# overlapping windows of 64 rows at stride 32, copied per batch

A Trainium2 kernel in Tile, and a series of changes to it. Each change is traced through the code, then its result is given.

Each batch of `x` is 128 blocks of 32 rows, and window w of the output is block w (half 0) followed by block w + 1 (half 1). Twelve batches in `staged` go through six SBUF tiles on `ring_s`: loads bring in all 128 blocks, and stores write each block to its two half-windows, spilling one row into each neighbouring batch. The other 20 batches in `direct` are copied from DRAM to DRAM: `ring_r` writes windows 48 to 62, and `ring_d` writes the rest in half-window blocks of 16. The half-window blocks in `spoilt`, which receive a spilled row, are written by `ring_d` only after `st.wait_stored`, and `store_pair` orders the stores of the two adjacent staged batches. `ring_d` ends by waiting for the full count of `done`, `rest`, the `back` semaphores and `ended`.

## The reference

~~~python
import numpy as np
def setup_inputs():
    batch, length, dim = (32, 4096, 256)
    window_size = 64
    stride = 32
    return {'x': np.random.randn(batch, length, dim).astype(np.float32), 'window_size': window_size, 'stride': stride}
def reference(x: np.ndarray, window_size: int, stride: int) -> np.ndarray:
    batch, length, dim = x.shape
    n_windows = (length - window_size) // stride + 1
    result = np.zeros((batch, n_windows, window_size, dim), dtype=np.float32)
    for i in range(n_windows):
        start = i * stride
        result[:, i] = x[:, start:start + window_size].copy()
    return result
import numpy as _np_drawn
_drawn = setup_inputs
def setup_inputs():
    _np_drawn.random.seed(210685406)
    return _drawn()
~~~

## The kernel

This version passes the check below.

~~~python
from contextlib import ExitStack
import concourse.bass as bass
import concourse.tile as tile
from concourse import mybir
from concourse._compat import with_exitstack
DIRECT, IN, OUT = 32768, 16384, 16384
class Copier:
    def __init__(self, x, out, B, L, D, W, S, n_win):
        assert W == 2 * S and L % S == 0
        self.x, self.out = x, out
        self.B = B
        self.blk = S * D
        self.nb = L // S
        self.nw = n_win
    def xap(self, block, dims):
        return bass.AP(self.x.tensor, self.x.offset + block * self.blk, dims)
    def oap(self, half_window, dims):
        return bass.AP(self.out.tensor, self.out.offset + half_window * self.blk, dims)
    def windows(self, q, b, w0, n, half=None, piece=DIRECT):
        blk = self.blk
        row = [1, 2 * blk if half is None else blk]
        h = half or 0
        return q.dma_start(
            out=self.oap((b * self.nw + w0) * 2 + h, [[2 * blk, n], row]),
            in_=self.xap(b * self.nb + w0 + h, [[blk, n], row]),
            max_dma_last_dim=piece,
        )
    def load(self, q, t, b, c, rows):
        p, step, n, unit = rows
        return q.dma_start(
            out=t[p : p + (n - 1) * step + 1 : step, :],
            in_=self.xap(b * self.nb + c + p // unit, [[step // unit * self.blk, n], [1, self.blk]]),
            max_dma_last_dim=IN,
        )
    def store(self, q, t, b, c, rows, half):
        p, step, n, unit = rows
        w = b * self.nw + c + p // unit - half
        return q.dma_start(
            out=self.oap(2 * w + half, [[2 * step // unit * self.blk, n], [1, self.blk]]),
            in_=t[p : p + (n - 1) * step + 1 : step, :],
            max_dma_last_dim=OUT,
        )
class Staging:
    def __init__(self, c, tc, pool, dtype, items, bufs):
        self.c, self.items = c, items
        self.tiles = [pool.tile([128, c.blk], dtype, name=f"xb{i}") for i in range(bufs)]
        self.loaded = [tc.alloc_semaphore(f"loaded{i}") for i in range(bufs)]
        self.stored = [tc.alloc_semaphore(f"stored{i}") for i in range(bufs)]
        self.spilt = tc.alloc_semaphore("spilt")
        self.ended = tc.alloc_semaphore("ended")
        self.count = {sem: 0 for sem in (*self.loaded, *self.stored, self.spilt, self.ended)}
        self.after_load, self.after_store = {}, {}
    def issue(self, dma, sem):
        dma.then_inc(sem, 16)
        self.count[sem] += 16
    def load(self, q, g):
        i = g % len(self.tiles)
        b = self.items[g]
        if self.count[self.stored[i]]:
            q.wait_ge(self.stored[i], self.count[self.stored[i]])
        parts = [(k, 4, 32, 1) for k in range(4)] if g == 0 else [(0, 1, 128, 1)]
        for rows in parts:
            self.issue(self.c.load(q, self.tiles[i], b, 0, rows), self.loaded[i])
        self.after_load[g] = self.count[self.loaded[i]]
    def put(self, q, g, part, half, sem):
        k, n = part
        i = g % len(self.tiles)
        self.issue(self.c.store(q, self.tiles[i], self.items[g], 0, (k, n, 128 // n, 1), half), sem)
    def store(self, q, g):
        i = g % len(self.tiles)
        q.wait_ge(self.loaded[i], self.after_load[g])
        for half in (0, 1):
            n = 1 if (2 * g + half) % 4 == 3 else 2
            for k in range(n):
                self.put(q, g, (k, n), half, self.stored[i])
        self.after_store[g] = self.count[self.stored[i]]
    def store_pair(self, q, g):
        for k in (g, g + 1):
            q.wait_ge(self.loaded[k % len(self.tiles)], self.after_load[k])
        even, odd = (0, 2), (1, 2)
        for k, part, half in ((g, even, 1), (g, odd, 0), (g + 1, odd, 0), (g + 1, even, 1)):
            self.put(q, k, part, half, self.spilt)
        self.put(q, g, even, 0, self.ended)
        q.wait_ge(self.spilt, self.count[self.spilt])
        for k, part, half in ((g + 1, even, 0), (g, odd, 1), (g + 1, odd, 1)):
            self.put(q, k, part, half, self.ended)
    def wait_stored(self, q, g):
        if g in self.after_store:
            q.wait_ge(self.stored[g % len(self.tiles)], self.after_store[g])
        else:
            q.wait_ge(self.spilt, self.count[self.spilt])
    def run(self, q):
        bufs = len(self.tiles)
        for first in range(0, len(self.items), bufs):
            group = range(first, min(first + bufs, len(self.items)))
            for g in group:
                self.load(q, g)
            pair = group[-1] == len(self.items) - 1
            for g in group[:-2] if pair else group:
                self.store(q, g)
            if pair:
                self.store_pair(q, group[-2])
@with_exitstack
def kernel_body(
    ctx: ExitStack,
    tc: tile.TileContext,
    x: bass.AP,
    window_size: bass.AP,
    stride: bass.AP,
    out: bass.AP,
):
    nc = tc.nc
    W, S = int(window_size), int(stride)
    B, L, D = x.shape
    n_win = (L - W) // S + 1
    assert out.shape == (B, n_win, W, D)
    c = Copier(x, out, B, L, D, W, S, n_win)
    staged = [1, 4, 7, 10, 13, 16, 19, 22, 24, 26, B - 3, B - 2]
    place = {b: g for g, b in enumerate(staged)}
    direct = [b for b in range(B) if b not in staged]
    pool = ctx.enter_context(tc.tile_pool(name="xb", bufs=1))
    st = Staging(c, tc, pool, x.dtype, staged, 6)
    ring_d, ring_s, ring_r = nc.sync, nc.scalar, nc.gpsimd
    done = tc.alloc_semaphore("done")
    rest = tc.alloc_semaphore("rest")
    back = {i: tc.alloc_semaphore(f"back{i}") for i in (7, 11, 16, 17)}
    total = {done: 0, rest: 0, **dict.fromkeys(back.values(), 0)}
    def count(dma, sem):
        dma.then_inc(sem, 16)
        total[sem] += 16
    def blocks(part):
        for b, w, half in part:
            count(c.windows(ring_d, b, w, 16, half), done)
    def remainder(b, w, n, half=None, piece=DIRECT, sem=rest):
        count(c.windows(ring_r, b, w, n, half, piece), sem)
    first, last = 48, B - 1
    halves = [(b, w + (15 if w >= first else 0), half) for b in direct for w in range(0, 112, 16) for half in (0, 1)]
    spoilt = {(b + d, 0 if d > 0 else c.nw - 16, 0 if d > 0 else 1): g for b, g in place.items() for d in (1, -1) if b + d in direct}
    halves = [h for h in halves if h not in spoilt]
    spoilt = sorted(spoilt, key=spoilt.get)
    with tc.tile_critical():
        st.run(ring_s)
        pairs = iter([(first + d, half) for d in (0, 2) for half in (0, 1)])
        for i, b in enumerate(direct[:-1]):
            if i in (8, 9, 12, 13):
                w, half = next(pairs)
                remainder(last, w, 2, half, DIRECT // 2)
            if i == 4:
                remainder(last, first + 4, 11)
            remainder(b, first, 15, piece=DIRECT // 2 if i in (1, 3, 4, 15, 18) else DIRECT, sem=back.get(i, rest))
        ring_r.drain()
        blocks(halves[:1])
        ring_d.wait_ge(back[7], 16)
        blocks(halves[1:2])
        ring_d.wait_ge(back[11], 16)
        blocks(halves[2:3])
        ring_d.wait_ge(back[16], 16)
        blocks(halves[3:4])
        ring_d.wait_ge(back[17], 16)
        blocks(halves[4:])
        for h in spoilt:
            b = h[0] + (-1 if h[1] == 0 else 1)
            st.wait_stored(ring_d, place[b])
            blocks([h])
        total[st.ended] = st.count[st.ended]
        for sem, n in total.items():
            ring_d.wait_ge(sem, n)
_INS = ['x', 'window_size', 'stride']
_OUTS = [((32, 127, 64, 256), 'float32')]
_NUMBERS = {'window_size': 64, 'stride': 32}
def kernel(**inputs):
    import numpy as _np
    import concourse.bacc as _bacc
    import concourse.tile as _tile
    from concourse import mybir as _mybir
    from concourse.bass_utils import run_bass_kernel_spmd as _run
    nc = _bacc.Bacc("TRN2", target_bir_lowering=False, num_devices=1)
    arrays, args = {}, []
    for name in _INS:
        if name in _NUMBERS:
            args.append(_NUMBERS[name])
            continue
        a = _np.ascontiguousarray(inputs[name])
        if a.dtype.kind in "iu":
            a = a.astype(_np.int64)
        arrays[f"in_{name}_dram"] = a
        args.append(nc.dram_tensor(f"in_{name}_dram", a.shape, _mybir.dt.from_np(a.dtype), kind="ExternalInput").ap())
    for i, (shape, dtype) in enumerate(_OUTS):
        dt = _mybir.dt.from_np(_np.dtype(dtype))
        args.append(nc.dram_tensor(f"out_{i}_dram", shape, dt, kind="ExternalOutput").ap())
    with _tile.TileContext(nc) as tc:
        kernel_body(tc, *args)
    r = _run(nc, [arrays], core_ids=[0])
    got = tuple(r.results[0][f"out_{i}_dram"] for i in range(len(_OUTS)))
    return got[0]
~~~

## The check

Each version is built for the chip and then run in the instruction-level simulator with its race detector on. The run must end, and the outputs must be finite and agree with the reference within bounds. A version can fail by a data race (a PSUM bank conflict among them), a semaphore race, a deadlock, NaN or inf, wrong values, a read of memory that it has not written, or a refusal by the build. The simulator fills memory that was never written with NaN and refuses most reads of bytes that still belong to an earlier tile. Tile gives a tile its slot at its first write; tiles of one tag take their slots in the order in which the code first writes them, while other ready work may be reordered; a deadlock over slots is found when the kernel is built.

## Change 1, to the kernel above

~~~diff
--- before.py
+++ after.py
@@ -70,7 +70,7 @@
         i = g % len(self.tiles)
         q.wait_ge(self.loaded[i], self.after_load[g])
         for half in (0, 1):
-            n = 1 if (2 * g + half) % 4 == 3 else 2
+            n = 2 if (2 * g + half) % 4 < 2 else 1
             for k in range(n):
                 self.put(q, g, (k, n), half, self.stored[i])
         self.after_store[g] = self.count[self.stored[i]]
@@ -123,16 +123,16 @@
     ring_d, ring_s, ring_r = nc.sync, nc.scalar, nc.gpsimd
     done = tc.alloc_semaphore("done")
     rest = tc.alloc_semaphore("rest")
-    back = {i: tc.alloc_semaphore(f"back{i}") for i in (7, 11, 16, 17)}
-    total = {done: 0, rest: 0, **dict.fromkeys(back.values(), 0)}
+    back = tc.alloc_semaphore("back")
+    total = {done: 0, rest: 0, back: 0}
     def count(dma, sem):
         dma.then_inc(sem, 16)
         total[sem] += 16
     def blocks(part):
         for b, w, half in part:
             count(c.windows(ring_d, b, w, 16, half), done)
-    def remainder(b, w, n, half=None, piece=DIRECT, sem=rest):
-        count(c.windows(ring_r, b, w, n, half, piece), sem)
+    def remainder(i, b, w, n, half=None, piece=DIRECT):
+        count(c.windows(ring_r, b, w, n, half, piece), back if i == len(direct) - 4 and n == 15 else rest)
     first, last = 48, B - 1
     halves = [(b, w + (15 if w >= first else 0), half) for b in direct for w in range(0, 112, 16) for half in (0, 1)]
     spoilt = {(b + d, 0 if d > 0 else c.nw - 16, 0 if d > 0 else 1): g for b, g in place.items() for d in (1, -1) if b + d in direct}
@@ -142,22 +142,16 @@
         st.run(ring_s)
         pairs = iter([(first + d, half) for d in (0, 2) for half in (0, 1)])
         for i, b in enumerate(direct[:-1]):
-            if i in (8, 9, 12, 13):
+            if i in (12, 15, 17, 18):
                 w, half = next(pairs)
-                remainder(last, w, 2, half, DIRECT // 2)
-            if i == 4:
-                remainder(last, first + 4, 11)
-            remainder(b, first, 15, piece=DIRECT // 2 if i in (1, 3, 4, 15, 18) else DIRECT, sem=back.get(i, rest))
+                remainder(i, last, w, 2, half, DIRECT // 2)
+            if i == len(direct) - 2:
+                remainder(i, last, first + 4, 11)
+            remainder(i, b, first, 15, piece=DIRECT // 2 if i in (0, 1, 2, 7, 11, 15) else DIRECT)
         ring_r.drain()
         blocks(halves[:1])
-        ring_d.wait_ge(back[7], 16)
-        blocks(halves[1:2])
-        ring_d.wait_ge(back[11], 16)
-        blocks(halves[2:3])
-        ring_d.wait_ge(back[16], 16)
-        blocks(halves[3:4])
-        ring_d.wait_ge(back[17], 16)
-        blocks(halves[4:])
+        ring_d.wait_ge(back, 16)
+        blocks(halves[1:])
         for h in spoilt:
             b = h[0] + (-1 if h[1] == 0 else 1)
             st.wait_stored(ring_d, place[b])
~~~

The change replaces the four `back` semaphores by one, alters which staged stores are split in two, and moves the pieces of batch `last` and the half-size transfers to other turns of the `remainder` loop. Two things are to be checked: whether `back` receives exactly the one increment of 16 that `ring_d` awaits, and whether windows 48 to 62 of batch `last` are each written in both halves.

`direct` holds 20 batches, so the loop over `direct[:-1]` runs i from 0 to 18. `remainder` counts on `back` only under `i == len(direct) - 4 and n == 15`, which is i = 16. At that turn both `i in (12, 15, 17, 18)` and `i == len(direct) - 2` are false, so one transfer is issued, with n = 15. `back` gets one increment of 16, and `total` records it. `ring_r` waits for nothing inside the loop, so `ring_d.wait_ge(back, 16)` is met.

For batch 31, `pairs` yields (48, 0), (48, 1), (50, 0) and (50, 1), one at each of the four listed turns, each with n = 2. Windows 48 to 51 are written in both halves. At i = 18, `remainder(i, last, first + 4, 11)` writes windows 52 to 62 whole.

In `store`, the staged split becomes 4 transfers for even `g` and 2 for odd. With n = 2 the parts are the even and odd rows, with n = 1 all 128, so each half stores every row, and `self.after_store[g]` takes its value from `self.count`.

Verdict: it passes the check.

Result: the version passed the check.

## Change 2, on top of change 1

~~~diff
--- before.py
+++ after.py
@@ -123,35 +123,41 @@
     ring_d, ring_s, ring_r = nc.sync, nc.scalar, nc.gpsimd
     done = tc.alloc_semaphore("done")
     rest = tc.alloc_semaphore("rest")
-    back = tc.alloc_semaphore("back")
-    total = {done: 0, rest: 0, back: 0}
+    total = {done: 0, rest: 0}
     def count(dma, sem):
         dma.then_inc(sem, 16)
         total[sem] += 16
-    def blocks(part):
+    def blocks(part, piece=DIRECT):
         for b, w, half in part:
-            count(c.windows(ring_d, b, w, 16, half), done)
-    def remainder(i, b, w, n, half=None, piece=DIRECT):
-        count(c.windows(ring_r, b, w, n, half, piece), back if i == len(direct) - 4 and n == 15 else rest)
+            count(c.windows(ring_d, b, w, 16, half, piece), done)
     first, last = 48, B - 1
     halves = [(b, w + (15 if w >= first else 0), half) for b in direct for w in range(0, 112, 16) for half in (0, 1)]
     spoilt = {(b + d, 0 if d > 0 else c.nw - 16, 0 if d > 0 else 1): g for b, g in place.items() for d in (1, -1) if b + d in direct}
     halves = [h for h in halves if h not in spoilt]
     spoilt = sorted(spoilt, key=spoilt.get)
+    rows = [(b, first + r, 5, None) for b in direct[:-1] for r in (0, 5, 10)]
+    rows += [(last, first + r, n, None) for r, n in ((2, 5), (7, 5), (12, 3))]
+    odd = [(last, first + r, 1, half) for r in (0, 1) for half in (0, 1)]
+    drip, engine = [], 0
+    for i, part in enumerate(rows):
+        if engine == 4 and i >= len(rows) * (5 - len(odd)) // 6 and odd:
+            drip.append(odd.pop(0))
+            engine += 1
+        drip.append(part)
+        engine = (engine + part[2]) % 16
+    assert not odd
+    marks = [tc.alloc_semaphore(f"mark{i}") for i in range(len(drip) - 1)]
+    at = [len(halves) * (i + 1) // len(drip) for i in range(len(marks))]
+    total.update({sem: 0 for sem in marks})
     with tc.tile_critical():
         st.run(ring_s)
-        pairs = iter([(first + d, half) for d in (0, 2) for half in (0, 1)])
-        for i, b in enumerate(direct[:-1]):
-            if i in (12, 15, 17, 18):
-                w, half = next(pairs)
-                remainder(i, last, w, 2, half, DIRECT // 2)
-            if i == len(direct) - 2:
-                remainder(i, last, first + 4, 11)
-            remainder(i, b, first, 15, piece=DIRECT // 2 if i in (0, 1, 2, 7, 11, 15) else DIRECT)
+        for i, (b, w, n, half) in enumerate(drip):
+            if i:
+                ring_r.wait_ge(done, 16 * (len(halves) * i // len(drip)))
+            count(c.windows(ring_r, b, w, n, half), rest)
         ring_r.drain()
-        blocks(halves[:1])
-        ring_d.wait_ge(back, 16)
-        blocks(halves[1:])
+        for i, h in enumerate(halves):
+            blocks([h], DIRECT if i % 4 != 2 else DIRECT // 2)
         for h in spoilt:
             b = h[0] + (-1 if h[1] == 0 else 1)
             st.wait_stored(ring_d, place[b])
~~~

The change cuts the `ring_r` remainders into the short list `drip`, paces them by waits on `done`, and halves the piece size of every fourth `ring_d` block. Two things are to be checked: whether `drip` covers windows 48 to 62 of every direct batch, and whether each intermediate count of `done` that `ring_r` awaits is a sound wait while later blocks increment the same semaphore.

`rows` gives each of the 19 batches in `direct[:-1]` three entries of 5 windows, from 48, 53 and 58. Batch 31 gets windows 50 to 54, 55 to 59 and 60 to 62, and `odd` adds its windows 48 and 49 in each half, inserted at i = 20, 23, 42 and 45. `drip` has 64 entries and covers windows 48 to 62.

`halves` holds 280 − 22 = 258 blocks, all counted on `done`, and `ring_d` issues them with no wait between. Entry 1 runs `ring_r.wait_ge(done, 16 * (len(halves) * i // len(drip)))`, and 258 // 64 = 4 makes that 64. Each block has 16 rows on 16 engines, and each engine adds 1 when its own share lands. The Trainium skill's page "DMA: Bandwidth & Descriptors" states that later transfers on a shared semaphore can fill an earlier count. Eight engines through eight blocks also make 64.

So increments other than the first four blocks' satisfy the wait: a semaphore race. The wait guards no bytes, since `drip` and `halves` write different windows, so a chip would still copy correctly; the check fails it.

Verdict: it fails with a semaphore race.

Result: the version failed with a semaphore race.

~~~text
SemaphoreRace: Pool (I-140) waits for semaphore $114 done >= 64, which can be met by SP (I-266) (incremented it to 16), SP (I-267) (incremented it to 32), SP (I-268) (incremented it to 48), SP (I-269) (incremented it to 64) and also by SP (I-292) (incremented it to 432), SP (I-293) (incremented it to 448), SP (I-294) (incremented it to 464), SP (I-295) (incremented it to 480): on hardware the wait may pass after either.
~~~

## Change 3, on top of change 1

~~~diff
--- before.py
+++ after.py
@@ -140,14 +140,12 @@
     spoilt = sorted(spoilt, key=spoilt.get)
     with tc.tile_critical():
         st.run(ring_s)
-        pairs = iter([(first + d, half) for d in (0, 2) for half in (0, 1)])
         for i, b in enumerate(direct[:-1]):
-            if i in (12, 15, 17, 18):
-                w, half = next(pairs)
-                remainder(i, last, w, 2, half, DIRECT // 2)
+            if i in (12, 15):
+                remainder(i, last, first, 2, int(i > 12), DIRECT // 2)
             if i == len(direct) - 2:
-                remainder(i, last, first + 4, 11)
-            remainder(i, b, first, 15, piece=DIRECT // 2 if i in (0, 1, 2, 7, 11, 15) else DIRECT)
+                remainder(i, last, first + 2, 13)
+            remainder(i, b, first, 15, piece=DIRECT // 2 if i in (0, 1, 2, 6) else DIRECT)
         ring_r.drain()
         blocks(halves[:1])
         ring_d.wait_ge(back, 16)
~~~

The change cuts the half-window transfers of batch `last` from four to two, those of windows 48 and 49, widens that batch's other transfer to 13 windows, and alters which remainders use half-size pieces. Two things are to be checked: whether these three transfers cover both halves of windows 48 to 62 of batch `last`, and whether `back` still receives exactly the one increment of 16 that `ring_d` awaits.

At i = 12 the call `remainder(i, last, first, 2, int(i > 12), DIRECT // 2)` passes half 0, and at i = 15 it passes half 1. Half 0 is not `None`, so `windows` uses rows of one block with h = 0. These two transfers write windows 48 and 49 of batch 31 in each half. At i = 18, `remainder(i, last, first + 2, 13)` has `half=None`, so its rows are two blocks long and it writes windows 50 to 62 whole. Together that is 2 + 13 = 15 windows, each half once.

`remainder` picks `back` for `i == len(direct) - 4 and n == 15`, with 20 batches i = 16. The calls for batch 31 fall at turns 12, 15 and 18 and carry n = 2 or 13, so none qualifies. The one call at i = 16 has n = 15 and adds 16. `ring_r` waits for nothing in this loop, so `ring_d.wait_ge(back, 16)` is met.

The list `(0, 1, 2, 6)` only chooses `piece`, which cuts rows without altering which bytes are copied.

Verdict: it passes the check.

Result: the version passed the check.

## Change 4, on top of change 3

~~~diff
--- before.py
+++ after.py
@@ -123,33 +123,42 @@
     ring_d, ring_s, ring_r = nc.sync, nc.scalar, nc.gpsimd
     done = tc.alloc_semaphore("done")
     rest = tc.alloc_semaphore("rest")
-    back = tc.alloc_semaphore("back")
-    total = {done: 0, rest: 0, back: 0}
+    total = {done: 0, rest: 0}
     def count(dma, sem):
         dma.then_inc(sem, 16)
-        total[sem] += 16
-    def blocks(part):
+        if sem in total:
+            total[sem] += 16
+    def blocks(part, piece=DIRECT, sem=done):
         for b, w, half in part:
-            count(c.windows(ring_d, b, w, 16, half), done)
-    def remainder(i, b, w, n, half=None, piece=DIRECT):
-        count(c.windows(ring_r, b, w, n, half, piece), back if i == len(direct) - 4 and n == 15 else rest)
+            count(c.windows(ring_d, b, w, 16, half, piece), sem)
     first, last = 48, B - 1
     halves = [(b, w + (15 if w >= first else 0), half) for b in direct for w in range(0, 112, 16) for half in (0, 1)]
     spoilt = {(b + d, 0 if d > 0 else c.nw - 16, 0 if d > 0 else 1): g for b, g in place.items() for d in (1, -1) if b + d in direct}
     halves = [h for h in halves if h not in spoilt]
     spoilt = sorted(spoilt, key=spoilt.get)
+    rows = [(b, first + r, 5, None) for b in direct[:-1] for r in (0, 5, 10)]
+    rows += [(last, first + r, n, None) for r, n in ((2, 5), (7, 5), (12, 3))]
+    odd = [(last, first + r, 1, half) for r in (0, 1) for half in (0, 1)]
+    drip, engine = [], 0
+    for i, part in enumerate(rows):
+        if engine == 4 and i >= len(rows) * (5 - len(odd)) // 6 and odd:
+            drip.append(odd.pop(0))
+            engine += 1
+        drip.append(part)
+        engine = (engine + part[2]) % 16
+    assert not odd
+    marks = [tc.alloc_semaphore(f"mark{i}") for i in range(len(drip) - 1)]
+    at = [len(halves) * (i + 1) // len(drip) for i in range(len(marks))]
     with tc.tile_critical():
         st.run(ring_s)
-        for i, b in enumerate(direct[:-1]):
-            if i in (12, 15):
-                remainder(i, last, first, 2, int(i > 12), DIRECT // 2)
-            if i == len(direct) - 2:
-                remainder(i, last, first + 2, 13)
-            remainder(i, b, first, 15, piece=DIRECT // 2 if i in (0, 1, 2, 6) else DIRECT)
+        for i, (b, w, n, half) in enumerate(drip):
+            if i:
+                ring_r.wait_ge(marks[i - 1], 16)
+            count(c.windows(ring_r, b, w, n, half), rest)
         ring_r.drain()
-        blocks(halves[:1])
-        ring_d.wait_ge(back, 16)
-        blocks(halves[1:])
+        for i, h in enumerate(halves):
+            sem = marks[at.index(i)] if i in at else done
+            blocks([h], DIRECT if i % 4 != 2 else DIRECT // 2, sem)
         for h in spoilt:
             b = h[0] + (-1 if h[1] == 0 else 1)
             st.wait_stored(ring_d, place[b])
~~~

The change cuts the `ring_r` remainders into the list `drip`, paces them by `marks` that chosen `ring_d` blocks increment, and leaves `marks` out of `total`. Two things are to be checked: whether the blocks counted on `marks` are known to be complete when the final waits on `total` end, and whether the positions in `at` are distinct and within `halves`, so that every mark is incremented.

`count` adds to `total` only for semaphores already in it, so the closing waits of `ring_d` name `done`, `rest` and `ended` but no mark. `drip` has 64 entries, and each entry i from 1 on passes `ring_r.wait_ge(marks[i - 1], 16)` before its transfer, which adds 16 to `rest`. `ring_d` waits for `rest` at 64 × 16 = 1024, which needs all 64 entries. Once that holds, `ring_r` has seen all 63 marks at 16. One block feeds each mark, and the full 16 means that block has landed. The other 195 blocks and the 22 of `spoilt` are on `done`, at 217 × 16 = 3472.

`at` holds 258 × (i + 1) // 64 for i from 0 to 62. Neighbouring values differ by 4 or 5, the first is 4 and the last 253, and `halves` has positions 0 to 257. So `marks[at.index(i)]` gives each mark one block. `ring_d` issues all of `halves` without awaiting `ring_r`, so every mark rises.

Verdict: it passes the check.

Result: the version passed the check.

## Change 5, to the kernel above

~~~diff
--- before.py
+++ after.py
@@ -44,62 +44,55 @@
     def __init__(self, c, tc, pool, dtype, items, bufs):
         self.c, self.items = c, items
         self.tiles = [pool.tile([128, c.blk], dtype, name=f"xb{i}") for i in range(bufs)]
-        self.loaded = [tc.alloc_semaphore(f"loaded{i}") for i in range(bufs)]
-        self.stored = [tc.alloc_semaphore(f"stored{i}") for i in range(bufs)]
-        self.spilt = tc.alloc_semaphore("spilt")
-        self.ended = tc.alloc_semaphore("ended")
-        self.count = {sem: 0 for sem in (*self.loaded, *self.stored, self.spilt, self.ended)}
-        self.after_load, self.after_store = {}, {}
-    def issue(self, dma, sem):
+        self.sems = {k: [tc.alloc_semaphore(f"{k}{i}") for i in range(bufs)] for k in ("load", "left", "right", "odd")}
+        self.count = {sem: 0 for sems in self.sems.values() for sem in sems}
+        self.at = {("odd", g): 32 * (g // bufs + 1) for g in range(len(items))}
+    def issue(self, dma, kind, g):
+        sem = self.sems[kind][g % len(self.tiles)]
         dma.then_inc(sem, 16)
         self.count[sem] += 16
+        if kind != "odd":
+            self.at[kind, g] = self.count[sem]
+    def wait(self, q, kind, g):
+        if (kind, g) in self.at:
+            q.wait_ge(self.sems[kind][g % len(self.tiles)], self.at[kind, g])
+    def tile(self, g):
+        return self.tiles[g % len(self.tiles)]
     def load(self, q, g):
-        i = g % len(self.tiles)
-        b = self.items[g]
-        if self.count[self.stored[i]]:
-            q.wait_ge(self.stored[i], self.count[self.stored[i]])
+        for kind in ("left", "right", "odd"):
+            self.wait(q, kind, g - len(self.tiles))
         parts = [(k, 4, 32, 1) for k in range(4)] if g == 0 else [(0, 1, 128, 1)]
         for rows in parts:
-            self.issue(self.c.load(q, self.tiles[i], b, 0, rows), self.loaded[i])
-        self.after_load[g] = self.count[self.loaded[i]]
-    def put(self, q, g, part, half, sem):
-        k, n = part
-        i = g % len(self.tiles)
-        self.issue(self.c.store(q, self.tiles[i], self.items[g], 0, (k, n, 128 // n, 1), half), sem)
+            self.issue(self.c.load(q, self.tile(g), self.items[g], 0, rows), "load", g)
+    def put(self, q, kind, g, half, k, step, n):
+        self.issue(self.c.store(q, self.tile(g), self.items[g], 0, (half + k, step, n, 1), half), kind, g)
     def store(self, q, g):
-        i = g % len(self.tiles)
-        q.wait_ge(self.loaded[i], self.after_load[g])
-        for half in (0, 1):
-            n = 1 if (2 * g + half) % 4 == 3 else 2
-            for k in range(n):
-                self.put(q, g, (k, n), half, self.stored[i])
-        self.after_store[g] = self.count[self.stored[i]]
-    def store_pair(self, q, g):
-        for k in (g, g + 1):
-            q.wait_ge(self.loaded[k % len(self.tiles)], self.after_load[k])
-        even, odd = (0, 2), (1, 2)
-        for k, part, half in ((g, even, 1), (g, odd, 0), (g + 1, odd, 0), (g + 1, even, 1)):
-            self.put(q, k, part, half, self.spilt)
-        self.put(q, g, even, 0, self.ended)
-        q.wait_ge(self.spilt, self.count[self.spilt])
-        for k, part, half in ((g + 1, even, 0), (g, odd, 1), (g + 1, odd, 1)):
-            self.put(q, k, part, half, self.ended)
-    def wait_stored(self, q, g):
-        if g in self.after_store:
-            q.wait_ge(self.stored[g % len(self.tiles)], self.after_store[g])
-        else:
-            q.wait_ge(self.spilt, self.count[self.spilt])
+        self.wait(q, "load", g)
+        for half, kind in enumerate(("left", "right")):
+            rows = [(0, 2, 64)] if (2 * g + half) % 4 == 3 else [(0, 4, 32), (2, 4, 32)]
+            for k, step, n in (*rows, (1, 4, 32), (3, 4, 16)):
+                self.put(q, kind, g, half, k, step, n)
+    def odd(self, q, g, half):
+        self.wait(q, "load", g)
+        self.wait(q, *(("left", g) if half else ("right", g - 1)))
+        self.put(q, "odd", g, half, 67, 4, 15)
+    def groups(self):
+        n = len(self.tiles)
+        return [range(k, min(k + n, len(self.items))) for k in range(0, len(self.items), n)]
     def run(self, q):
-        bufs = len(self.tiles)
-        for first in range(0, len(self.items), bufs):
-            group = range(first, min(first + bufs, len(self.items)))
+        for group in self.groups():
             for g in group:
                 self.load(q, g)
-            pair = group[-1] == len(self.items) - 1
-            for g in group[:-2] if pair else group:
+            for g in group:
                 self.store(q, g)
-            if pair:
-                self.store_pair(q, group[-2])
+    def run_odd(self, q):
+        for g in range(len(self.items)):
+            for half in (0, 1):
+                self.odd(q, g, half)
+    def finish(self, q):
+        for g in self.groups()[-1]:
+            for kind in ("left", "odd", "right"):
+                self.wait(q, kind, g)
 @with_exitstack
 def kernel_body(
     ctx: ExitStack,
@@ -135,9 +128,6 @@
         count(c.windows(ring_r, b, w, n, half, piece), sem)
     first, last = 48, B - 1
     halves = [(b, w + (15 if w >= first else 0), half) for b in direct for w in range(0, 112, 16) for half in (0, 1)]
-    spoilt = {(b + d, 0 if d > 0 else c.nw - 16, 0 if d > 0 else 1): g for b, g in place.items() for d in (1, -1) if b + d in direct}
-    halves = [h for h in halves if h not in spoilt]
-    spoilt = sorted(spoilt, key=spoilt.get)
     with tc.tile_critical():
         st.run(ring_s)
         pairs = iter([(first + d, half) for d in (0, 2) for half in (0, 1)])
@@ -148,6 +138,7 @@
             if i == 4:
                 remainder(last, first + 4, 11)
             remainder(b, first, 15, piece=DIRECT // 2 if i in (1, 3, 4, 15, 18) else DIRECT, sem=back.get(i, rest))
+        st.run_odd(ring_r)
         ring_r.drain()
         blocks(halves[:1])
         ring_d.wait_ge(back[7], 16)
@@ -158,13 +149,10 @@
         blocks(halves[3:4])
         ring_d.wait_ge(back[17], 16)
         blocks(halves[4:])
-        for h in spoilt:
-            b = h[0] + (-1 if h[1] == 0 else 1)
-            st.wait_stored(ring_d, place[b])
-            blocks([h])
-        total[st.ended] = st.count[st.ended]
-        for sem, n in total.items():
-            ring_d.wait_ge(sem, n)
+        for sem in (*back.values(), rest):
+            ring_d.wait_ge(sem, total[sem])
+        st.finish(ring_d)
+        ring_d.wait_ge(done, total[done])
 _INS = ['x', 'window_size', 'stride']
 _OUTS = [((32, 127, 64, 256), 'float32')]
 _NUMBERS = {'window_size': 64, 'stride': 32}
~~~

The change splits staged stores into `left`, `right` and `odd` parts with their own semaphores, moves the `odd` stores to `ring_r`, and drops the `spoilt` rewrites and `store_pair`. Two things are to be checked: whether the row ranges cover all 127 windows of a staged batch in each half without spilling into its neighbours, and whether the waits among `ring_s` and `ring_r` on these semaphores form no cycle.

`put` passes row `half + k`, and `Copier.store` subtracts `half`, so the windows written are k, k + step and so on. In each half the stores on `ring_s` write windows 0 to 126 even (one transfer of 64 or two of 32), 1 to 125 by 4 (32), and 3 to 63 by 4 (16). `odd` writes 67 to 123 by 4 (15). That is 64 + 32 + 16 + 15 = 127 windows, none outside the batch, so nothing spills and `halves` can keep all 280 blocks.

On `ring_s`, `load` of g = 6 to 11 waits for `left`, `right` and `odd` of g − 6. The `odd` stores of g ≤ 5 on `ring_r` wait for `load` of g, `right` of g − 1 and `left` of g. All of these belong to the first group, issued on `ring_s` before `load` of 6. Each g adds 2 × 16 = 32 to its `odd` semaphore, which fits the value `32 * (g // bufs + 1)` preset in `self.at`.

The second group's stores on `ring_s` await only `load`, so no circle forms. `finish` awaits all three kinds for g = 6 to 11.

Verdict: it passes the check.

Result: the version passed the check.

## Change 6, on top of change 3

~~~diff
--- before.py
+++ after.py
@@ -123,33 +123,42 @@
     ring_d, ring_s, ring_r = nc.sync, nc.scalar, nc.gpsimd
     done = tc.alloc_semaphore("done")
     rest = tc.alloc_semaphore("rest")
-    back = tc.alloc_semaphore("back")
-    total = {done: 0, rest: 0, back: 0}
+    total = {done: 0, rest: 0}
     def count(dma, sem):
         dma.then_inc(sem, 16)
         total[sem] += 16
-    def blocks(part):
+    def blocks(part, piece=DIRECT, sem=done):
         for b, w, half in part:
-            count(c.windows(ring_d, b, w, 16, half), done)
-    def remainder(i, b, w, n, half=None, piece=DIRECT):
-        count(c.windows(ring_r, b, w, n, half, piece), back if i == len(direct) - 4 and n == 15 else rest)
+            count(c.windows(ring_d, b, w, 16, half, piece), sem)
     first, last = 48, B - 1
     halves = [(b, w + (15 if w >= first else 0), half) for b in direct for w in range(0, 112, 16) for half in (0, 1)]
     spoilt = {(b + d, 0 if d > 0 else c.nw - 16, 0 if d > 0 else 1): g for b, g in place.items() for d in (1, -1) if b + d in direct}
     halves = [h for h in halves if h not in spoilt]
     spoilt = sorted(spoilt, key=spoilt.get)
+    rows = [(b, first + r, 5, None) for b in direct[:-1] for r in (0, 5, 10)]
+    rows += [(last, first + r, n, None) for r, n in ((2, 5), (7, 5), (12, 3))]
+    odd = [(last, first + r, 1, half) for r in (0, 1) for half in (0, 1)]
+    drip, engine = [], 0
+    for i, part in enumerate(rows):
+        if engine == 4 and i >= len(rows) * (5 - len(odd)) // 6 and odd:
+            drip.append(odd.pop(0))
+            engine += 1
+        drip.append(part)
+        engine = (engine + part[2]) % 16
+    assert not odd
+    marks = [tc.alloc_semaphore(f"mark{i}") for i in range(len(drip) - 1)]
+    at = [len(halves) * (i + 1) // len(drip) for i in range(len(marks))]
+    total.update({sem: 0 for sem in marks})
     with tc.tile_critical():
         st.run(ring_s)
-        for i, b in enumerate(direct[:-1]):
-            if i in (12, 15):
-                remainder(i, last, first, 2, int(i > 12), DIRECT // 2)
-            if i == len(direct) - 2:
-                remainder(i, last, first + 2, 13)
-            remainder(i, b, first, 15, piece=DIRECT // 2 if i in (0, 1, 2, 6) else DIRECT)
+        for i, (b, w, n, half) in enumerate(drip):
+            if i:
+                ring_r.wait_ge(done, 16 * (len(halves) * i // len(drip)))
+            count(c.windows(ring_r, b, w, n, half), rest)
         ring_r.drain()
-        blocks(halves[:1])
-        ring_d.wait_ge(back, 16)
-        blocks(halves[1:])
+        for i, h in enumerate(halves):
+            sem = marks[at.index(i)] if i in at else done
+            blocks([h], DIRECT if i % 4 != 2 else DIRECT // 2, sem)
         for h in spoilt:
             b = h[0] + (-1 if h[1] == 0 else 1)
             st.wait_stored(ring_d, place[b])
~~~

The change cuts the `ring_r` remainders into the list `drip`, paces them by waits on `done`, and counts some `ring_d` blocks on `marks` instead of `done`. Two things are to be checked: whether `drip` covers windows 48 to 62 of every direct batch, and whether the increments left on `done` reach each count that `ring_r` awaits.

`rows` covers windows 48 to 62 of 19 batches and 50 to 62 of batch 31; `odd` adds both halves of its windows 48 and 49. The 64 entries of `drip` cover what they must.

`at` sends 63 of the 258 blocks to `marks`, which leaves 195 on `done`, plus 22 from `spoilt`: 217 × 16 = 3472. `ring_d` issues the `halves` blocks with no wait between. Entry 1 waits for `done` at 16 × (258 // 64) = 64. A block's 16 comes from 16 engines that finish independently, as the Trainium skill's page "DMA: Bandwidth & Descriptors" states, so 64 can be made by the first four blocks or by shares of later ones. The wait can be met by either, which is a semaphore race. It guards no bytes, so this wait alone would not harm a chip.

A second fault lies further on: entry 55 waits for 16 × 221 = 3536, more than `done` ever receives, and a chip would hang there. Entry 1 comes 54 entries earlier on `ring_r`, so the race is met first.

Verdict: it fails with a semaphore race.

Result: the version failed with a semaphore race.

~~~text
SemaphoreRace: Pool (I-140) waits for semaphore $114 done >= 64, which can be met by SP (I-266) (incremented it to 16), SP (I-267) (incremented it to 32), SP (I-268) (incremented it to 48), SP (I-269) (incremented it to 64) and also by SP (I-291) (incremented it to 320), SP (I-292) (incremented it to 336), SP (I-293) (incremented it to 352), SP (I-295) (incremented it to 368): on hardware the wait may pass after either.
~~~

## Change 7, on top of change 3

~~~diff
--- before.py
+++ after.py
@@ -123,33 +123,42 @@
     ring_d, ring_s, ring_r = nc.sync, nc.scalar, nc.gpsimd
     done = tc.alloc_semaphore("done")
     rest = tc.alloc_semaphore("rest")
-    back = tc.alloc_semaphore("back")
-    total = {done: 0, rest: 0, back: 0}
+    total = {done: 0, rest: 0}
     def count(dma, sem):
         dma.then_inc(sem, 16)
         total[sem] += 16
-    def blocks(part):
+    def blocks(part, piece=DIRECT, sem=done):
         for b, w, half in part:
-            count(c.windows(ring_d, b, w, 16, half), done)
-    def remainder(i, b, w, n, half=None, piece=DIRECT):
-        count(c.windows(ring_r, b, w, n, half, piece), back if i == len(direct) - 4 and n == 15 else rest)
+            count(c.windows(ring_d, b, w, 16, half, piece), sem)
     first, last = 48, B - 1
     halves = [(b, w + (15 if w >= first else 0), half) for b in direct for w in range(0, 112, 16) for half in (0, 1)]
     spoilt = {(b + d, 0 if d > 0 else c.nw - 16, 0 if d > 0 else 1): g for b, g in place.items() for d in (1, -1) if b + d in direct}
     halves = [h for h in halves if h not in spoilt]
     spoilt = sorted(spoilt, key=spoilt.get)
+    rows = [(b, first + r, 5, None) for b in direct[:-1] for r in (0, 5, 10)]
+    rows += [(last, first + r, n, None) for r, n in ((2, 5), (7, 5), (12, 3))]
+    odd = [(last, first + r, 1, half) for r in (0, 1) for half in (0, 1)]
+    drip, engine = [], 0
+    for i, part in enumerate(rows):
+        if engine == 4 and i >= len(rows) * (5 - len(odd)) // 6 and odd:
+            drip.append(odd.pop(0))
+            engine += 1
+        drip.append(part)
+        engine = (engine + part[2]) % 16
+    assert not odd
+    marks = [tc.alloc_semaphore(f"mark{i}") for i in range(len(drip) - 1)]
+    at = [len(halves) * (i + 1) // len(drip) for i in range(len(marks))]
+    total.update({sem: 0 for sem in marks})
     with tc.tile_critical():
         st.run(ring_s)
-        for i, b in enumerate(direct[:-1]):
-            if i in (12, 15):
-                remainder(i, last, first, 2, int(i > 12), DIRECT // 2)
-            if i == len(direct) - 2:
-                remainder(i, last, first + 2, 13)
-            remainder(i, b, first, 15, piece=DIRECT // 2 if i in (0, 1, 2, 6) else DIRECT)
+        for i, (b, w, n, half) in enumerate(drip):
+            if i:
+                ring_r.wait_ge(marks[i - 1], 16)
+            count(c.windows(ring_r, b, w, n, half), rest)
         ring_r.drain()
-        blocks(halves[:1])
-        ring_d.wait_ge(back, 16)
-        blocks(halves[1:])
+        for i, h in enumerate(halves):
+            sem = marks[at.index(i)] if i in at else done
+            blocks([h], DIRECT if i % 4 != 2 else DIRECT // 2, sem)
         for h in spoilt:
             b = h[0] + (-1 if h[1] == 0 else 1)
             st.wait_stored(ring_d, place[b])
~~~

The change cuts the `ring_r` remainders into the list `drip`, makes each entry after the first wait on a mark that a chosen `ring_d` block increments, and adds `marks` to `total`. Two things are to be checked: whether each semaphore in `marks` is incremented by exactly one block of `halves`, and whether `drip` covers both halves of windows 48 to 62 in every direct batch.

`drip` has 64 entries, so `marks` has 63 semaphores. `at` holds 258 × (i + 1) // 64 for i from 0 to 62: values 4, 8 and on to 253, each 4 or 5 above the one before and all below `len(halves)` = 258. In the loop, `sem = marks[at.index(i)] if i in at else done` therefore gives each mark one block and 16. No other transfer uses them, since `spoilt` blocks take the default `done` and `ring_r` counts on `rest`. A wait for 16 on a semaphore with a single 16 can be met in one way only. `ring_d` issues `halves` without awaiting `ring_r`, so every entry of `drip` gets its turn, and `total` holds 16 for each mark.

Entries of `rows` have half `None`, so a row is two blocks and both halves are written. They cover 48 to 52, 53 to 57 and 58 to 62 for 19 batches, and 50 to 62 for batch 31. The four of `odd` write its windows 48 and 49 in half 0 and half 1, and `assert not odd` holds with insertions at i = 20, 23, 42 and 45.

Verdict: it passes the check.

Result: the version passed the check.
